# A change to a kernel

A Trainium2 kernel in Tile. Each change is traced through the code before it is run; then its result is given, and at the end why.

## The inputs

From the reference program:

~~~python
D_MODEL = 2048
BATCH = 1
SEQ = 256
DEPTH = 2
N_A = DEPTH // 2
N_B = DEPTH - N_A
A_QK_DIM = 128
A_V_DIM = 2 * A_QK_DIM
A_HEADS = D_MODEL // A_V_DIM
A_WIDTH = A_HEADS * A_V_DIM
B_HEAD_DIM = 128
B_HEADS = D_MODEL // B_HEAD_DIM
B_WIDTH = B_HEADS * B_HEAD_DIM
BLOCK = 128
NEG = -1e30
EPS = 1e-5
DN_ALPHA = (2.0 * DEPTH) ** 0.25
DN_BETA = (8.0 * DEPTH) ** -0.25
DEPTH_2 = 1
GRID_W = 64
CTX_LEN = 256
N_MIXERS = 2
S5_GROUP = 16
S5_GROUPS = D_MODEL // S5_GROUP
S5_STATE = 64
S5_DT_MIN = 0.001
S5_DT_MAX = 0.1
HG_HEADS = 16
HG_DK = D_MODEL // HG_HEADS
HG_DV = D_MODEL // HG_HEADS
HG_CHUNK = 32
MLP_HIDDEN = 4 * D_MODEL
NORM_EPS = 1e-6
_drawn_inputs = setup_inputs
def setup_inputs(seed=0):
    out = dict(first_inputs(seed))
    for name, value in second_inputs(seed + 1).items():
        if name != "x":
            out[name + "_2"] = value
    return out
def setup_inputs(seed=0):
    import zlib
    import numpy as np
    out = dict(_drawn_inputs(seed))
    spreads = {}
    factors = {'b_mod': 5.731,
     'a_lam_q1': 7.892,
     'a_lam_k1': 8.0,
     'a_lam_q2': 8.0,
     'a_lam_k2': 6.597,
     'a_subln_g': 25.873,
     'kv_b_mod': 8.0,
     'ctx_2': 83.456,
     'c_ctx_2': 158.848,
     'norm_mix_pre_2': 3.799,
     'norm_mix_post_2': 4.011,
     'norm_mlp_pre_2': 3.584,
     'norm_mlp_post_2': 4.133,
     's5_a_re_2': 200.0,
     's5_a_im_2': 3.732,
     's5_log_dt_2': 4.764,
     's5_b_re_2': 4.348,
     's5_b_im_2': 4.294,
     's5_c_re_2': 4.315,
     's5_c_im_2': 4.269}
    for name, (base, spread) in spreads.items():
        noise = np.random.default_rng([zlib.crc32(name.encode()), seed]).standard_normal(out[name].shape)
        drawn = base * np.exp(spread * noise) if base else spread * noise
        out[name] = __import__('jax').numpy.asarray(drawn.astype(out[name].dtype))
    for name, factor in factors.items():
        out[name] = (out[name] * factor).astype(out[name].dtype)
    return out
~~~

## The kernel

This version passes the check below. Parts that the changes do not touch are left out, as marked.

~~~python
import itertools
import math
import numpy as np
import concourse.bass as bass
import concourse.tile as tile
from concourse import mybir
from concourse.masks import make_identity
F32 = mybir.dt.float32
F32R = mybir.dt.float32r
I32 = mybir.dt.int32
AF = mybir.ActivationFunctionType
ALU = mybir.AluOpType
# ... lines 13 to 16 left out
T = 256
KT = 16
# ... lines 19 to 32 left out
for _i, _n in enumerate(
    ["c", "c2", "cc"] + [f"bm0_{s}" for s in range(3)] + [f"bm1_{s}" for s in range(3)]
    + [f"bkv_{s}" for s in range(2)] + [f"bm2_{s}" for s in range(6)]
    + ["lg0", "lg1", "lb0", "lb1", "mixpre", "mixpost", "mlppre", "mlppost"]):
    VEC[_n] = _i
NV = len(VEC)
def view(t, off, dims):
    return bass.AP(tensor=t.tensor, offset=t.offset + off,
                   ap=[list(t.ap[0])] + [list(d) for d in dims])
def bc(ap, n):
    return bass.AP(tensor=ap.tensor, offset=ap.offset, ap=[list(d) for d in ap.ap] + [[0, n]])
class K:
    def __init__(self, tc, I, O):
        self.tc, self.nc, self.I, self.O = tc, tc.nc, I, O
# ... lines 47 to 55 left out
    def _split(self):
# ... lines 57 to 59 left out
        raw = self.raw.tile([128, 2048], F32, name=f"w{j}", tag="raw")
        nc.sync.dma_start(raw, self.items[j])
        H, L = [], []
        for s in range(2):
            h = self.hl.tile([128, 8, 128], F32R, name=f"wh{j}_{s}", tag="H")
            l = self.hl.tile([128, 8, 128], F32R, name=f"wl{j}_{s}", tag="L")
            src = raw[:, s * 1024:(s + 1) * 1024].rearrange("p (k c) -> p k c", c=128)
            nc.scalar.copy(h, src)
            nc.vector.tensor_sub(l, src, h)
            H.append(h)
            L.append(l)
        self.ready[j] = (H, L)
# ... lines 72 to 79 left out
    def mm_t(self, a):
        H, L = self.weights()
        ps = self.pj.tile([128, T], F32, name="pj", tag="pj")
        for kt in range(KT):
            h, l = H[kt // 8][:, kt % 8], L[kt // 8][:, kt % 8]
# ... lines 85 to 89 left out
    def mm_n(self, a, half):
        H, L = self.weights()
        if half == 0:
            self.vps = self.pj.tile([128, 2, T], F32, name="pjv", tag="pj")
        ps = self.vps
        for i in range(2):
            s = slice(i * 128, i * 128 + 128)
            for k in range(8):
                aH, aL = a(8 * half + k)
                h = H[k // 4].rearrange("p a c -> p (a c)")[:, (k % 4) * T:(k % 4 + 1) * T]
                l = L[k // 4].rearrange("p a c -> p (a c)")[:, (k % 4) * T:(k % 4 + 1) * T]
                self.nc.tensor.matmul(ps[:, i], aH[:, s], h, start=half == 0 and i == 0 and k == 0, stop=False)
                self.nc.tensor.matmul(ps[:, i], aH[:, s], l, start=False, stop=False)
                self.nc.tensor.matmul(ps[:, i], aL[:, s], h, start=False,
                                      stop=half == 1 and i == 1 and k == 7)
        return ps
    def gemv(self, w, width, seg, c, outs, biases):
# ... lines 107 to 109 left out
        for half in range(2):
            c0 = seg * 2048 + half * 1024
            g = acc = None
            npe = 0
            for ch in range(8):
# ... lines 115 to 118 left out
                if eng == "pe" or nv == 2 or (ch == 7 and g is not None):
                    if g is None:
# ... lines 121 to 127 left out
                else:
                    for s in range(2):
                        cc = self.cv[c][:, ch * 2 + s:ch * 2 + s + 1]
                        if acc is None:
# ... lines 132 to 138 left out
            if g is not None:
                gs = self.t1.tile([128, 256], F32, name="gs", tag="t1")
                nc.scalar.copy(gs, g)
                for b in range(2):
                    nc.tensor.matmul(r[:, b], gs[:, b * 128:b * 128 + 128], self.sel,
                                     start=b == 0, stop=b == 1 and acc is None)
            if acc is not None:
                for kt in range(8):
                    nc.tensor.matmul(r[:, kt % 2, kt // 2, 0:1], acc[:, kt * 128:kt * 128 + 128], self.ones,
                                     start=g is None and kt == 0, stop=kt == 7)
# ... lines 149 to 155 stand in the diff
        next(gen)
        self.bgq.append((name, gen))
    def policy(self, *engines):
        self.pol = itertools.cycle(engines)
    def bg(self, n=1, eng=None):
        for _ in range(n):
            e = eng or next(self.pol)
            if e and self.bgq:
                try:
                    self.bgq[0][1].send(e)
                except StopIteration:
                    self.bgq.pop(0)
    def bg_finish(self, name, eng="pe"):
        while any(n == name for n, _ in self.bgq):
            self.bg(1, eng)
    def rsqrt(self, v):
# ... lines 172 to 176 left out
        for _ in range(3):
# ... lines 178 to 187 left out
    def colsum(self, ps, src, first, last):
        for i in range(2):
            self.nc.tensor.matmul(ps[:, i:i + 1], src[:, i * 128:i * 128 + 128], self.ones,
# ... lines 191 to 199 left out
    def layer_norm_stats(self, z):
# ... lines 201 to 205 left out
        for q in range(4):
            s = slice(4 * q, 4 * q + 4)
            nc.vector.tensor_add(z[:, s], z[:, s], mb[:, None, :].to_broadcast([128, 4, T]))
            sq = self.sq.tile([128, 4, T], F32, name="sq", tag="sq")
            nc.scalar.activation(sq, z[:, s], AF.Square)
            for j in range(4):
                self.colsum(ps, sq[:, j], q == 0 and j == 0, q == 3 and j == 3)
        return self.spread(self.rstd(ps, 1.0 / 2048, LN_EPS))
    def small_bg(self, out, a, b, c, d):
        nc = self.nc
        o1 = self.vt.tile([128, KT], F32, name=out + "s")
        nc.vector.scalar_tensor_tensor(o1, b, 1.0, a, op0=ADD, op1=MUL)
        if c is None:
            return o1, d
        o2 = self.vt.tile([128, KT], F32, name=out + "b")
        nc.vector.scalar_tensor_tensor(o2, b, 1.0, c, op0=ADD, op1=MUL)
        nc.vector.tensor_add(o2, o2, d)
        return o1, o2
    def affine_split(self, src, S, B, dst, rb=None):
        nc = self.nc
        for j in range(KT):
            s, b = S[:, j:j + 1], B[:, j:j + 1]
            u = self.tmp("u")
            if rb is None:
                nc.vector.tensor_scalar(u, src[:, j], s, None, op0=MUL)
            else:
                nc.vector.scalar_tensor_tensor(u, src[:, j], s, rb, op0=MUL, op1=MUL)
            aH, aL = dst(j)
            nc.scalar.activation(aH, u, AF.Identity, bias=b)
            nc.vector.scalar_tensor_tensor(aL, u, b, aH, op0=ADD, op1=SUB)
    def pair(self, name):
        H, L = self.act_tile(F32R, name + "H"), self.act_tile(F32R, name + "L")
        return lambda kt: (H[:, kt], L[:, kt])
# ... lines 239 to 251 left out
            nc.vector.tensor_scalar(n, w, -1.0, None, op0=ADD)
            nc.vector.tensor_mul(q, q, w)
            nc.vector.tensor_add(n, n, q)
        else:
            nc.vector.scalar_tensor_tensor(n, q, 1.0, w, op0=ADD, op1=MUL)
        return n
    def cmul(self, o, a, b, t):
# ... lines 259 to 268 stand in the diff
    def s5_compact(self):
        nc, v = self.nc, self.nc.vector
        scr = self.scr
        s = [scr[:, i] for i in range(32)]
        are, aim, ldt = s[0], s[1], s[2]
        t4 = [s[3], s[4], s[5], s[6]]
        dt = self.s5_exp(ldt, t4)
        x, th = s[7], s[8]
        v.tensor_mul(x, are, dt)
        v.tensor_mul(th, aim, dt)
# ... lines 279 to 286 left out
        nc.scalar.activation(s1, r, AF.Sin)
        nc.scalar.activation(s2, r, AF.Sin, scale=0.5)
        cm = s[14]
        v.scalar_tensor_tensor(cm, s2, -2.0, s2, op0=MUL, op1=MUL)
        dr, di = s[15], s[16]
        v.scalar_tensor_tensor(dr, cm, 1.0, em, op0=ADD, op1=MUL)
# ... lines 293 to 341 stand in the diff
            nc.scalar.copy(a[:, :, 1], cur[0])
# ... lines 343 to 349 stand in the diff
        v = self.nc.vector
        def rep(a):
            return bass.AP(tensor=a.tensor, offset=a.offset,
# ... lines 353 to 367 stand in the diff
            v.tensor_sub(wt[:, :, 0], f[0], f[1])
            self.s5_prod(t, bt[:, :, 0], bt[:, :, 1], lr, li, 1)
            v.tensor_add(wt[:, :, 1], f[0], f[1])
            nc.gpsimd.dma_start(self.d_b[b], wt.rearrange("p g r d x -> p g r (d x)")[:, :, :, 48:80])
            ws = self.s5p.tile([128, 8, 2, 128], F32, name="ws", tag="ws")
            for q in range(4):
                pt = self.m.tile([128, 4, 128], F32, name="wps", tag="m")
                for i in range(4):
                    gi, ri = q * 2 + i // 2, i % 2
                    nc.tensor.transpose(pt[:, i], wt[:, gi, ri].rearrange("p d x -> p (d x)"), self.idn)
                nc.scalar.copy(ws[:, 2 * q:2 * q + 2].rearrange("p g r x -> p (g r) x"), pt)
            nc.gpsimd.dma_start(self.d_w[b], ws.rearrange("p g r x -> p (g r x)"))
            yield
    def s5_outputs_table(self, W):
        nc, v = self.nc, self.nc.vector
# ... lines 383 to 399 stand in the diff
            nc.scalar.copy(vt[:, :, :, 144:160], cg[:, :, 1])
# ... lines 401 to 406 stand in the diff
            kk = self.m.tile([128, 4, 2, 64], F32, name="kps", tag="m")
            for i in range(4):
                for d in range(2):
                    for ri in range(2):
                        for g2 in range(2):
                            rows = slice(64 * g2, 64 * g2 + 64)
                            nc.tensor.matmul(kk[64 * g2:64 * g2 + 16, i, d], bb[rows, i, ri, 16 * d:16 * d + 16],
                                             vt[rows, i, ri, 96 * d:96 * d + 64], start=ri == 0, stop=ri == 1)
            for g2 in range(2):
                o = slice(64 * g2, 64 * g2 + 16)
                k2 = kk[o].rearrange("p g d (k h) -> p g d k h", h=16)
                nc.scalar.copy(z[o, :, 3:7], k2[:, :, 0])
                nc.scalar.copy(z[o, :, 0:3], k2[:, :, 1, 0:3])
                idb = self.idn[o, o]
                v.tensor_mul(dg[o], bc(self.dcol[o, 4 * hb:4 * hb + 4], 16),
# ... lines 422 to 439 stand in the diff
        o2 = self.m.tile([128, 8, 64], F32, name="o2", tag="m")
        for g in range(8):
            nc.tensor.transpose(o2[:, g], uc[:, g].rearrange("p a b -> p (a b)"), self.idn[:64, :64])
        nc.scalar.copy(dst, o2)
    def chunk_inputs(self, w, U, q, evac):
        nc = self.nc
        inc = [self.m.tile([128, 4, 2, 64], F32, name="inc", tag="m") for _ in range(2)]
        for i in range(4):
            gi = q * 4 + i
            for ri in range(2):
                for g2 in range(2):
                    for d in range(2):
                        rows = slice(64 * d, 64 * d + 64)
                        cols = slice(64 * g2, 64 * g2 + 64)
                        nc.tensor.matmul(inc[d][cols, i, ri], w[rows, gi, ri, cols], U(g2)[rows, gi],
# ... lines 455 to 457 left out
    def run(self):
        tc, nc, I = self.tc, self.nc, self.I
        from contextlib import ExitStack
        with ExitStack() as es:
# ... lines 462 to 465 left out
            self.d_m = dp.tile([8, 128, 512], F32, name="d_m")
            self.d_b = dp.tile([8, 128, 8, 2, 32], F32, name="d_b")
            self.d_lv = dp.tile([8, 128, 128], F32, name="d_lv")
            self.d_pw = dp.tile([128, 12, 256], F32, name="d_pw")
            self.cp = pool("consts", 1)
            self.vt = pool("vecs", 1)
            self.sm = pool("small", 6)
            self.raw = pool("raw", 4)
            self.t1 = pool("t1", 5)
            self.ga = pool("ga", 1)
            self.sq = pool("sq", 1)
            self.pj = pool("pj", 3, space=PSUM)
            self.m = pool("m", 5, space=PSUM)
# ... lines 479 to 487 stand in the diff
            self.mk = [mod(f"mk_{i}") for i in range(2)]
            self.m2 = [mod(f"m2_{i}") for i in range(6)]
# ... lines 490 to 505 stand in the diff
            items += [I["kv_k"][j] for j in range(16)] + [I["kv_v"][j] for j in range(16)]
            items += [I["b_in"][h + 16 * i] for h in range(16) for i in range(2)]
            items += [I["b_out"][j] for j in range(16)]
            self.n_l1 = len(items)
            items += [I["glu"][j + 16 * i] for j in range(16) for i in range(2)]
            self.n_s5 = len(items)
            for q in range(4):
                items += [I["mlp_in"][q * 16 + j] for j in range(16)]
                items += [I["mlp_out"][q, j] for j in range(16)]
# ... lines 515 to 520 stand in the diff
            with tc.tile_pool(name="kv", bufs=32) as self.kv, tc.tile_pool(name="act1", bufs=3) as self.act, \
                    tc.tile_pool(name="hl1", bufs=6) as self.hl:
                self.layer1()
            with tc.tile_pool(name="s5s", bufs=2) as self.sp, tc.tile_pool(name="s5u", bufs=1) as self.up, \
                    tc.tile_pool(name="hl2", bufs=4) as self.hl:
                self.s5_mix()
            with tc.tile_pool(name="act3", bufs=5) as self.act, tc.tile_pool(name="hl3", bufs=6) as self.hl:
                self.mlp()
    def V(self, n):
        i = VEC[n] * KT
        return self.vecs[:, i:i + KT]
    def consts(self):
        nc, I = self.nc, self.I
        cp = self.cp
        self.vecs = cp.tile([128, NV * KT], F32, name="vecs")
        nc.sync.dma_start(self.vecs, I["vecs"])
        lam = cp.tile([128, 6], F32, name="lam")
        nc.sync.dma_start(lam, I["lam"])
        self.subg = cp.tile([128, 2], F32, name="subg")
        self.dcol = cp.tile([128, 64], F32, name="dcol")
        nc.sync.dma_start(self.dcol, I["s5d"])
        self.bf = cp.tile([16, 1], F32, name="bf")
        nc.sync.dma_start(self.bf, I["bf"])
# ... lines 544 to 552 left out
        cs = cp.tile([128, 3 * KT], F32, name="csilu")
        nc.scalar.activation(th, self.vecs[:, 0:3 * KT], AF.Tanh, scale=0.5)
        nc.vector.scalar_tensor_tensor(cs, th, 1.0, self.vecs[:, 0:3 * KT], op0=ADD, op1=MUL)
        nc.vector.tensor_scalar(cs, cs, 0.5, None, op0=MUL)
        for i, n in enumerate(("c", "c2", "cc")):
            self.cv[n] = cs[:, i * KT:(i + 1) * KT]
        for n in ("c", "c2"):
# ... lines 560 to 562 left out
            if n == "c2":
# ... lines 564 to 577 left out
        self.dm = cp.tile([128, 384], F32, name="dm")
        ji = self.sq.tile([128, 384], I32, name="ji", tag="sq")
        nc.gpsimd.iota(ji[:, 0:128], pattern=[[1, 128]], base=0, channel_multiplier=-1)
        nc.gpsimd.iota(ji[:, 128:384], pattern=[[1, 256]], base=-128, channel_multiplier=-1)
        nc.vector.tensor_copy(self.dm, ji)
        fut = self.ga.tile([128, 384], F32, name="fut", tag="gacc")
        nc.vector.tensor_scalar(fut, self.dm, 0.5, -1e30, op0=ALU.is_gt, op1=MUL)
        nc.vector.tensor_add(self.dm, self.dm, fut)
    def a_order(self):
        o = []
        for h in range(8):
            for base in (16, 0, 32, 48):
                o += [base + 2 * h, base + 2 * h + 1]
# ... lines 591 to 607 stand in the diff
        m0 = self.m0
        s1 = self.vt.tile([128, KT], F32, name="s1_0")
        nc.vector.tensor_scalar(s1, m0[1], 1.0, None, op0=ADD)
        self.upto(self.n_l0)
        self.prefetch(2)
        h_ = self.pair("h")
        self.affine_split(self.x, s1, m0[0], h_)
# ... lines 615 to 624 left out
        def scores(h, i):
            slope = 2.0 ** (-8.0 * (h + 1) / 8)
            n = 128 * (i + 1)
            ps = self.m.tile([128, 2, n], F32, name="sc", tag="m")
# ... lines 629 to 632 left out
            for c in range(2):
                nc.vector.scalar_tensor_tensor(pp[:, c], self.dm[:, off:off + n], slope, ps[:, c], op0=MUL, op1=ADD)
# ... lines 635 to 645 left out
        def trans():
# ... lines 647 to 650 left out
            nc.scalar.copy(aT, ps)
        def pv():
            ps = self.m.tile([128, 2, T], F32, name="pv", tag="m")
            for e in range(2):
                es = slice(e * 128, e * 128 + 128)
# ... lines 656 to 658 left out
            nc.scalar.copy(o, ps)
# ... lines 660 to 670 left out
        def gate(h):
            rb = self.spread(st["r"])
            for e in range(2):
                j = 2 * h + e
                f = self.tmp("of")
                nc.vector.tensor_mul(f, o[:, e], rb)
                aH, aL = o_(j)
                nc.scalar.copy(aH, f)
                nc.vector.tensor_sub(aL, f, aH)
# ... lines 680 to 687 stand in the diff
                ps = self.mm_t(h_)
                if i == 0 and prev is not None:
                    trans()
                nc.scalar.copy(kT[:, i], ps)
                step()
            if prev is not None:
                pv()
            for i in range(2):
                ps = self.mm_t(h_)
                nc.scalar.mul(qT[:, i], ps, QS)
                if prev is not None:
# ... lines 699 to 703 left out
                step()
            for i in range(2):
                ps = self.mm_n(h_, i)
                if i:
                    nc.scalar.copy(v, ps)
                scores(h, i)
                step()
            for i in range(2):
# ... lines 712 to 715 left out
                step()
# ... lines 717 to 722 left out
        self.bg_finish("m0_2")
        self.out_norm(o_, m0[2])
    def out_norm(self, o_, gate):
# ... lines 726 to 728 left out
        for j in range(KT):
# ... lines 730 to 735 left out
            self.bg()
        self.colsum(self.zsum, z[:, KT - 1], False, True)
    def layer1(self):
        nc, V = self.nc, self.V
        z = self.x
        for i in (1, 0):
            self.bg_finish(f"mk_{i}")
        self.upto(self.n_l1)
        self.prefetch(2)
        S, B = self.small_bg("lk", V("lg0"), self.mk[1], V("lb0"), self.mk[0])
# ... lines 746 to 749 left out
        nc.gpsimd.dma_start(wz, self.I["wz"])
        wzH = self.t1.tile([128, KT, 16], F32R, name="wzH", tag="t1")
        wzL = self.t1.tile([128, KT, 16], F32R, name="wzL", tag="t1")
        nc.scalar.copy(wzH, wz)
# ... lines 754 to 760 left out
        for j in range(KT):
            nc.vector.scalar_tensor_tensor(z[:, j], z[:, j], V("lg0")[:, j:j + 1], rb, op0=MUL, op1=MUL)
            nc.scalar.activation(z[:, j], z[:, j], AF.Identity, bias=V("lb0")[:, j:j + 1])
# ... lines 764 to 773 left out
        nc.vector.tensor_tensor_scan(F, self.ones[:16].to_broadcast([16, T]), fa, 0.0, op0=MUL, op1=ADD)
        nid = self.cp.tile([16, 16], F32, name="nid")
        nc.vector.tensor_scalar(nid, self.idn[:16, :16], -1.0, None, op0=MUL)
        fp = self.m.tile([128, 2, 16], F32, name="fp", tag="m")
        for i in range(2):
            nc.tensor.transpose(fp[:, i], F[:, i * 128:i * 128 + 128], self.idn[:16, :16])
# ... lines 780 to 787 stand in the diff
                t = self.kv.tile([128, T], F32, name=f"k{j}", tag="kv")
                nc.scalar.copy(t, ps)
                kT.append(t)
            else:
                ps = self.mm_n(k_, j % 2)
                if j % 2:
                    for h in range(2):
# ... lines 795 to 808 stand in the diff
        nc.vector.tensor_scalar(s1, self.m1[1], 1.0, None, op0=ADD)
        h_ = self.pair("h1")
        self.affine_split(self.x, s1, self.m1[0], h_)
        mask = self.dm
        nc.vector.tensor_scalar(mask, mask, -1e29, -1e30, op0=ALU.is_lt, op1=MUL)
        ws = self.ga.tile([128, 1280], F32, name="ws1", tag="ws1")
# ... lines 815 to 818 left out
        def scores(h):
# ... lines 820 to 827 left out
            for i in range(2):
                r = slice(128 * i, 256 * i + 128)
# ... lines 830 to 834 left out
            for i in range(2):
                r = slice(128 * i, 256 * i + 128)
                nc.vector.tensor_scalar(a[:, r], a[:, r], r2[:, i:i + 1], None, op0=MUL)
        def trans():
# ... lines 839 to 841 left out
            nc.scalar.copy(aT, ps)
        def pv(h):
            ps = self.m.tile([128, T], F32, name="pv1", tag="m")
            nc.tensor.matmul(ps[:, 0:128], v[h][:, 0], aT[:, 0:128], start=True, stop=True)
            nc.tensor.matmul(ps[:, 128:256], v[h][:, 0], aT[:, 128:256], start=True, stop=False)
            nc.tensor.matmul(ps[:, 128:256], v[h][:, 1], aT[:, 256:384], start=False, stop=True)
            f = self.tmp("of1")
            nc.vector.scalar_tensor_tensor(f, ps, 0.5, sg, op0=MUL, op1=MUL)
            aH = self.kv.tile([128, T], F32R, name=f"oH{h}", tag="kv")
            aL = self.kv.tile([128, T], F32R, name=f"oL{h}", tag="kv")
# ... lines 852 to 866 stand in the diff
            t = self.tmp("tg1")
            nc.scalar.activation(t, ps, AF.Tanh, scale=0.5)
# ... lines 869 to 878 stand in the diff
        self.bg_finish("m1_2")
        self.out_norm(lambda kt: o[kt], self.m1[2])
        rb = self.layer_norm_stats(z)
        ps = self.m.tile([128, 2], F32, name="rs1", tag="m")
        for j in range(KT):
            nc.vector.scalar_tensor_tensor(z[:, j], z[:, j], V("lg1")[:, j:j + 1], rb, op0=MUL, op1=MUL)
            nc.scalar.activation(z[:, j], z[:, j], AF.Identity, bias=V("lb1")[:, j:j + 1])
            sq = self.tmp("xsq")
            nc.scalar.activation(sq, z[:, j], AF.Square)
            self.colsum(ps, sq, j == 0, j == KT - 1)
        self.rb = self.spread(self.rstd(ps, 1.0 / 2048, RMS_EPS))
    def ctx_states(self, S, B):
        nc, v = self.nc, self.nc.vector
        sx = self.act.tile([128, 4096], F32, name="ctx_ws", tag="act")
        U = sx[:, 0:1024].rearrange("p (g a c) -> p g a c", g=2, a=8)
        inc = sx[:, 1024:2048].rearrange("p (g r c) -> p g r c", r=2, c=64)
        t1, t2 = sx[:, 2048:2560], sx[:, 2560:3072]
        pw = sx[:, 3072:3456].rearrange("p (l b c) -> p l b c", l=6, b=2)
        flat = inc.rearrange("p g r c -> p (g r) c")
        for b in range(8):
            w = self.raw.tile([128, 8, 2, 128], F32, name="wc", tag="raw")
            nc.sync.dma_start(w.rearrange("p g r x -> p (g r x)"), self.d_w[b])
            nc.gpsimd.dma_start(pw.rearrange("p l b c -> p (l b) c"), self.d_pw[:, :, 32 * b:32 * b + 32])
            for g2 in range(2):
                j = 8 * g2 + b
                u = self.tmp("uc_u")
                nc.gpsimd.dma_start(u, self.I["ctx"][:, j])
                v.scalar_tensor_tensor(u, u, S[:, j:j + 1], self.rbc, op0=MUL, op1=MUL)
                nc.scalar.activation(u, u, AF.Identity, bias=B[:, j:j + 1])
                self.to_chunks(u, U[:, g2])
            yield
            for q in range(2):
                def evac(d, ps):
                    dst = inc.rearrange("p (g d) r c -> p g d r c", d=2)[:, :, d]
                    nc.scalar.copy(dst, ps if d == 0 else view(ps, 63, [[128, 4], [64, 2], [-1, 64]]))
                self.chunk_inputs(w, lambda g2: U[:, g2], q, evac)
                n = 64
                rows = slice(16 * q, 16 * q + 16)
                for lev in range(6):
                    n //= 2
                    A, Bm = bc(pw[:, lev, 0, rows], n), bc(pw[:, lev, 1, rows], n)
                    x1 = t1[:, 0:16 * n].rearrange("p (g c) -> p g c", c=n)
                    x2 = t2[:, 0:16 * n].rearrange("p (g c) -> p g c", c=n)
                    v.tensor_mul(x1, flat[:, :, 0:2 * n:2], A)
                    v.tensor_mul(x2.rearrange("p (g r) c -> p g r c", r=2),
                                 view(inc, 64, [[128, 8], [-64, 2], [2, n]]),
                                 Bm.rearrange("p (g r) c -> p g r c", r=2))
                    v.tensor_add(x1, x1, flat[:, :, 1:2 * n:2])
                    v.tensor_add(flat[:, :, 0:n], x1, x2)
                g = 8 * b + 4 * q
                v.tensor_copy(self.s0[:, g:g + 4].rearrange("p g d r -> p (g d) r"), inc[:, :, :, 0])
                yield
    def s5_mix(self):
        nc, V = self.nc, self.V
        v = nc.vector
        x, rb = self.x, self.rb
        S = [self.sp.tile([128, 32, 2, 2, 64], F32, name=f"S{i}", tag="S") for i in range(2)]
        U = self.up.tile([128, 128, 64], F32, name="U")
        S1, B1 = self.small_bg("p1", V("mixpre"), self.m2[1], None, self.m2[0])
        self.policy("pe")
        st = self.ga.tile([128, 8, 128], F32, name="scan_t", tag="ws1")
        nc.gpsimd.dma_start(st[:, 4:8].rearrange("p a b -> p (a b)").rearrange("p (b c) -> p b c", b=2),
                            self.d_pw[:, 0:2])
        A = st[:, 4:6].rearrange("p a b -> p (a b)").rearrange("p (g d r) -> p g d r", d=2, r=2)
        Bm = st[:, 6:8].rearrange("p a b -> p (a b)").rearrange("p (g d r) -> p g d r", d=2, r=2)
        for hf in range(2):
            for j in [4 * hf + i for i in range(4)] + [8 + 4 * hf + i for i in range(4)]:
# ... lines 946 to 952 stand in the diff
                for q in range(2):
                    gi = 8 * (b - 4 * hf) + 4 * q
                    def evac(d, ps):
                        if d == 0:
                            nc.scalar.copy(S[hf][:, gi:gi + 4, 0, :, 1:64], ps[:, :, :, 0:63])
                        else:
                            nc.scalar.copy(S[hf][:, gi:gi + 4, 1, :, 0:63], ps[:, :, :, 1:64])
                    self.chunk_inputs(w, lambda g2: U[:, 64 * g2 + 8 * b:64 * g2 + 8 * b + 8], q, evac)
            nc.scalar.copy(S[hf][:, :, 0, :, 0], self.s0[:, 32 * hf:32 * hf + 32, 0])
            nc.scalar.copy(S[hf][:, :, 1, :, 63], self.s0[:, 32 * hf:32 * hf + 32, 1])
        def state(hf, c, swap=False):
            dims = [[256, 32], [128 + 63 - 2 * c, 2], [-64 if swap else 64, 2]]
            return view(S[hf], c + (64 if swap else 0), dims)
# ... lines 966 to 971 left out
        for group in order:
            gs = [(hf, c, slice(32 * hf, 32 * hf + 32)) for hf, c in group]
# ... lines 974 to 980 left out
        self.bg(24)
        zR = [None, None]
        z_ = lambda kt: (zR[kt % 8 // 4][:, kt // 8, kt % 4, 0], zR[kt % 8 // 4][:, kt // 8, kt % 4, 1])
        for hf in range(2):
            zz = []
            for b in range(4 * hf, 4 * hf + 4):
# ... lines 987 to 989 left out
                nc.sync.dma_start(mt.rearrange("p a b -> p (a b)"), self.d_m[b])
                y = self.m.tile([128, 4, 8, 16], F32, name="y5", tag="m")
                for i in range(8):
                    gi = 8 * b + i
                    gl = gi - 32 * hf
                    for k in range(5):
                        for g2 in range(2):
                            rows = slice(64 * g2, 64 * g2 + 64)
                            o = y[rows, :, i]
                            if k == 0:
                                l, r = U[rows, 64 * g2 + gi], mt[rows, i]
# ... lines 1001 to 1004 left out
                y2 = self.sq.tile([128, 4, 8, 16], F32, name="y2", tag="sq")
                z = self.hl.tile([128, 4, 8, 16], F32, name="zz", tag="H")
# ... lines 1007 to 1011 left out
                zz.append(z)
            zR[hf] = self.zp(hf)
            for b in range(4 * hf, 4 * hf + 4):
                for g2 in range(2):
                    rows = slice(64 * g2, 64 * g2 + 64)
                    zt = self.m.tile([128, 64, 4], F32, name="zt", tag="m")
                    for t in range(4):
                        nc.tensor.transpose(zt[:, :, t], zz[b - 4 * hf][rows, t].rearrange("p g h -> p (g h)"),
                                            self.idn[rows, rows])
                    ztf = zt.rearrange("p c t -> p (c t)")
                    aH, aL = z_(8 * g2 + b)
# ... lines 1023 to 1025 left out
        self.policy("pe", None)
        y = U.rearrange("p g c -> p (g c)")[:, 0:4096].rearrange("p (j t) -> p j t", j=KT)
        ss = self.m.tile([128, 2], F32, name="ys", tag="m")
        pend = None
        for j in range(KT):
            pa = self.mm_t(z_)
            af = self.tmp("ga")
            nc.scalar.copy(af, pa)
            self.bg()
            pg = self.mm_t(z_)
            if pend is not None:
# ... lines 1037 to 1040 left out
            sq = self.tmp("ysq")
            nc.scalar.activation(sq, y[:, j], AF.Square)
            pend = sq
            self.bg()
        self.colsum(ss, pend, False, True)
        for i in (2, 4, 3):
            self.bg_finish(f"m2_{i}")
        rb = self.spread(self.rstd(ss, 0.25 / 2048, RMS_EPS))
        gs = self.vt.tile([128, KT], F32, name="gs1")
        v.scalar_tensor_tensor(gs, self.m2[2], 0.5, V("mixpost"), op0=MUL, op1=MUL)
        ss2 = self.m.tile([128, 2], F32, name="ys2", tag="m")
        for j in range(KT):
            v.scalar_tensor_tensor(y[:, j], y[:, j], gs[:, j:j + 1], rb, op0=MUL, op1=MUL)
            v.tensor_add(x[:, j], x[:, j], y[:, j])
            sq = self.tmp("ysq")
            nc.scalar.activation(sq, x[:, j], AF.Square)
            self.colsum(ss2, sq, j == 0, j == KT - 1)
# ... lines 1058 to 1060 left out
    def mlp(self):
        nc, V = self.nc, self.V
# ... lines 1063 to 1066 left out
        S2, B2 = self.small_bg("p2", V("mlppre"), self.m2[4], None, self.m2[3])
# ... lines 1068 to 1072 left out
        self.policy("dve", None, None)
        pend = None
        for q in range(4):
            for j in range(KT):
# ... lines 1077 to 1082 left out
                nc.scalar.copy(aH, f)
                v.tensor_sub(aL, f, aH)
                self.bg()
            for j in range(KT):
                ps = self.mm_t(d_)
                if q == 0:
                    nc.scalar.copy(acc[:, j], ps)
                else:
                    v.tensor_add(acc[:, j], acc[:, j], ps)
                if q == 3:
                    if pend is not None:
                        self.colsum(ss3, pend, j == 1, False)
                    sq = self.tmp("msq")
                    nc.scalar.activation(sq, acc[:, j], AF.Square)
                    pend = sq
                self.bg()
        self.colsum(ss3, pend, False, True)
        self.bg_finish("m2_5")
        rb = self.spread(self.rstd(ss3, 1.0 / 2048, RMS_EPS))
        gs2 = self.vt.tile([128, KT], F32, name="gs2")
        v.tensor_mul(gs2, self.m2[5], V("mlppost"))
# ... lines 1104 to 1108 left out
    def rms_rb(self, x, eps):
        ps = self.m.tile([128, 2], F32, name="rs", tag="m")
        for q in range(4):
            sq = self.sq.tile([128, 4, T], F32, name="sq", tag="sq")
            self.nc.scalar.activation(sq, x[:, 4 * q:4 * q + 4], AF.Square)
            for j in range(4):
                self.colsum(ps, sq[:, j], q == 0 and j == 0, q == 3 and j == 3)
# ... lines 1116 to 1128 left out
def _layout(i):
    a = {n: np.asarray(v) for n, v in i.items() if not n.startswith("hg_")}
    o = {}
    v = {"c": a["c"][0], "c2": a["c_2"][0], "cc": a["c_ctx_2"]}
    for s in range(3):
        v[f"bm0_{s}"] = a["b_mod"][0, s * 2048:(s + 1) * 2048]
        v[f"bm1_{s}"] = a["b_mod"][1, s * 2048:(s + 1) * 2048]
    for s in range(2):
        v[f"bkv_{s}"] = a["kv_b_mod"][s * 2048:(s + 1) * 2048]
        v[f"lg{s}"] = a["ln_g"][s]
        v[f"lb{s}"] = a["ln_b"][s]
    for s in range(6):
        v[f"bm2_{s}"] = a["b_mod_2"][0, s * 2048:(s + 1) * 2048]
    v["mixpre"], v["mixpost"] = a["norm_mix_pre_2"][0], a["norm_mix_post_2"][0]
# ... lines 1143 to 1152 left out
    o["ctx"] = _tr(a["ctx_2"][0])
# ... lines 1154 to 1172 left out
    o["s5b"] = np.stack([gb(a["s5_b_re_2"][0]), gb(a["s5_b_im_2"][0])], axis=2)
    o["s5c"] = np.stack([gc(a["s5_c_re_2"][0]), gc(a["s5_c_im_2"][0])], axis=2)
# ... lines 1175 to 1191 left out
~~~

## The check

Each version is built for the chip and then run in the instruction-level simulator with its race detector on. The run must end, and the outputs must be finite and agree with the reference within bounds. A version can fail by a data race, a semaphore race, a deadlock, NaN or inf, wrong values, a read of memory that it has not written, or a refusal by the build. The simulator fills memory that was never written with NaN and refuses most reads of bytes that still belong to an earlier tile. Tile gives a tile its slot at its first write; tiles of one tag take their slots in the order in which the code first writes them, while other ready work may be reordered; a deadlock over slots is found when the kernel is built. The race detector takes semaphore waits and drains, with what follows from them, as order. Queue order serves between TensorE's matmuls and transposes, except in the row-tile case below; on another engine it does not order a compute instruction's write after an earlier compute instruction's read, whatever the distance. It also counts as data races, when nothing orders them, two engines on one PSUM bank and 32-partition quadrant, reads included; two matmuls from different row tiles of one tiling mode into one bank and quadrant; and two Pool instructions in which different Q7 cores both read or both write the same 16 partitions, the cores being counted from each operand's start partition. A wait on an engine's compute instruction covers its earlier compute instructions. Most reads of SBUF or PSUM bytes last written under another tensor's name are refused, padding included.

## Change 1, to the kernel above

~~~diff
--- before.py
+++ after.py
@@ -149,7 +149,7 @@
             for i in range(nv):
                 for b in range(2):
                     nc.vector.tensor_add(view(outs[i], half * 8 + b, [[2, 4]]), r[:, b, :, i],
-                                         view(biases[i], half * 8 + b, [[2, 4]]))
+                                         view(self.V(biases[i]), half * 8 + b, [[2, 4]]))
             if half == 0:
                 eng = yield
     def bg_add(self, name, gen):
@@ -259,10 +259,10 @@
         v = self.nc.vector
         v.tensor_mul(t[0], a[0], b[0])
         v.tensor_mul(t[1], a[1], b[1])
+        v.tensor_mul(t[2], a[0], b[1])
+        v.tensor_mul(t[3], a[1], b[0])
         v.tensor_sub(o[0], t[0], t[1])
-        v.tensor_mul(t[0], a[0], b[1])
-        v.tensor_mul(t[1], a[1], b[0])
-        v.tensor_add(o[1], t[0], t[1])
+        v.tensor_add(o[1], t[2], t[3])
     def s5_load(self):
         self.scr = self.act.tile([128, 32, 128], F32, name="scr", tag="act")
         self.nc.sync.dma_start(self.scr[:, 0:3], self.I["s5a"])
@@ -293,49 +293,52 @@
         v.tensor_add(dr, dr, cm)
         v.scalar_tensor_tensor(di, em, 1.0, s1, op0=ADD, op1=MUL)
         den = s[17]
-        ta, tb = s[18], s[19]
+        sc4 = (s[3], s[4], s[5], s[18])
+        ta, tb, t2, t3 = sc4
         v.tensor_mul(ta, are, are)
         v.tensor_mul(tb, aim, aim)
+        v.tensor_mul(t2, dr, are)
         v.tensor_add(den, ta, tb)
+        v.tensor_mul(t3, di, aim)
         v.reciprocal(den, den)
-        v.tensor_mul(ta, dr, are)
-        v.tensor_mul(tb, di, aim)
-        v.tensor_add(ta, ta, tb)
-        v.tensor_mul(s[20], ta, den)
         v.tensor_mul(ta, di, are)
         v.tensor_mul(tb, dr, aim)
+        v.tensor_add(t2, t2, t3)
         v.tensor_sub(ta, ta, tb)
+        v.tensor_mul(s[20], t2, den)
         v.tensor_mul(s[21], ta, den)
         l1 = (s[22], di)
         v.tensor_scalar(s[22], dr, 1.0, None, op0=ADD)
         l2, l3, l4 = (s[23], s[24]), (s[25], s[26]), (s[27], s[28])
         w0 = (s[20], s[21])
-        self.cmul(l2, l1, l1, (ta, tb))
-        self.cmul(l3, l2, l1, (ta, tb))
-        self.cmul(l4, l2, l2, (ta, tb))
-        lw = self.act.tile([128, 2, 64, 2, 4], F32, name="lw", tag="act")
-        lv = self.act.tile([128, 8, 2, 8, 2, 4], F32, name="lv", tag="act")
-        wk = (s[29], s[30])
-        for kk, l in ((0, None), (1, l1), (2, l2), (3, l3), (4, l4)):
-            if kk == 0:
-                cur = w0
-            elif kk < 4:
-                self.cmul(wk, w0, l, (ta, tb))
-                cur = wk
+        self.cmul(l2, l1, l1, sc4)
+        self.pack = self.act.tile([128, 4096], F32, name="s5pack", tag="act")
+        lw = self.pack[:, 0:1024].rearrange("p (i g d s) -> p i g d s", i=2, g=64, d=2)
+        self.cmul(l3, l2, l1, sc4)
+        for kk, l in ((0, None), (1, l1), (2, l2), (3, l3)):
+            cur = w0
+            if kk:
+                cur = (s[17 + 2 * (kk % 2)], s[29 + kk % 2])
+                self.cmul(cur, w0, l, sc4)
             for i in range(2):
-                if kk < 4:
-                    src = cur[i].rearrange("p (g d) -> p g d", d=2)
-                    nc.scalar.copy(lw[:, i, :, 0, 3 - kk], src[:, :, 0])
-                    nc.scalar.copy(lw[:, i, :, 1, kk], src[:, :, 1])
-                if kk:
-                    src = l[i].rearrange("p (b g d) -> p b g d", d=2, g=8)
-                    nc.scalar.copy(lv[:, :, i, :, 0, kk - 1], src[:, :, :, 0])
-                    nc.scalar.copy(lv[:, :, i, :, 1, 4 - kk], src[:, :, :, 1])
-        self.lw = lw
+                src = cur[i].rearrange("p (g d) -> p g d", d=2)
+                nc.scalar.copy(lw[:, i, :, 0, 3 - kk], src[:, :, 0])
+                nc.scalar.copy(lw[:, i, :, 1, kk], src[:, :, 1])
+        self.cmul(l4, l2, l2, sc4)
+        self.lw, self.pows = lw, (l1, l2, l3, l4)
+    def s5_powers(self):
+        nc = self.nc
+        s = [self.scr[:, i] for i in range(32)]
+        lv = self.pack[:, 1024:2048].rearrange("p (b i g d s) -> p b i g d s", b=8, i=2, g=8, d=2)
+        for kk, l in enumerate(self.pows):
+            for i in range(2):
+                src = l[i].rearrange("p (b g d) -> p b g d", d=2, g=8)
+                nc.scalar.copy(lv[:, :, i, :, 0, kk], src[:, :, :, 0])
+                nc.scalar.copy(lv[:, :, i, :, 1, 3 - kk], src[:, :, :, 1])
         for b in range(8):
             nc.gpsimd.dma_start(self.d_lv[b], lv[:, b].rearrange("p i g d s -> p (i g d s)"))
         pw = self.act.tile([128, 6, 2, 128, 2], F32, name="pw", tag="act")
-        cur, nxt = l4, (s[29], s[30])
+        cur, nxt = self.pows[3], (s[29], s[30])
         for lev in range(6):
             a, b = pw[:, lev, 0], pw[:, lev, 1]
             nc.scalar.copy(a[:, :, 0], cur[0])
@@ -343,7 +346,7 @@
             nc.scalar.mul(b[:, :, 0], cur[1], -1.0)
             nc.scalar.copy(b[:, :, 1], cur[1])
             if lev < 5:
-                self.cmul(nxt, cur, cur, (ta, tb))
+                self.cmul(nxt, cur, cur, [s[i] for i in (3, 4, 5, 18)])
                 cur, nxt = nxt, cur
         nc.gpsimd.dma_start(self.d_pw, pw.rearrange("p a b c d -> p (a b) (c d)"))
     def s5_prod(self, t, xr, xi, lr, li, part):
@@ -353,15 +356,14 @@
                            ap=[list(a.ap[0]), list(a.ap[1]), [0, 4], list(a.ap[2])])
         v.tensor_mul(t[0], rep(xr), bc(li if part else lr, 16))
         v.tensor_mul(t[1], rep(xi), bc(lr if part else li, 16))
-    def s5_inputs_table(self):
+    def s5_inputs_table(self, bts):
         nc, v = self.nc, self.nc.vector
-        tt = self.act.tile([128, 2, 16, 4, 16], F32, name="s5t", tag="act")
+        tt = self.pack[:, 2048:4096].rearrange("p (i a s h) -> p i a s h", i=2, s=4, h=16)
         t = [tt[:, i] for i in range(2)]
         f = [x.rearrange("p (g d) s h -> p g d (s h)", d=2) for x in t]
         for b in range(8):
             gd = slice(16 * b, 16 * b + 16)
-            bt = self.s5p.tile([128, 16, 2, 16], F32, name="s5b", tag="s5b")
-            nc.gpsimd.dma_start(bt, self.I["s5b"][:, gd])
+            bt = bts[:, gd]
             wt = self.s5p.tile([128, 8, 2, 2, 64], F32, name="wt", tag="wt")
             lr, li = [self.lw[:, i].rearrange("p g d s -> p (g d) s")[:, gd] for i in range(2)]
             self.s5_prod(t, bt[:, :, 0], bt[:, :, 1], lr, li, 0)
@@ -383,17 +385,23 @@
         t = [W[:, i * 512:i * 512 + 512].rearrange("p (a s h) -> p a s h", s=4, h=16) for i in range(2)]
         f = [x.rearrange("p (g d) s h -> p g (d s h)", d=2) for x in t]
         vt = W[:, 1024:2304].rearrange("p (g r x) -> p g r x", g=4, r=2)
-        c = W[:, 2304:2560].rearrange("p (a r h) -> p a r h", r=2, h=16)
-        l = W[:, 2560:2624].rearrange("p (i a s) -> p i a s", i=2, s=4)
-        bb = W[:, 2624:2880].rearrange("p (g r x) -> p g r x", g=4, r=2)
-        z = W[:, 2880:3328].rearrange("p (g k h) -> p g k h", g=4, k=7)
-        dg = W[:, 3328:3392].rearrange("p (g h) -> p g h", g=4)
+        cs, ls, bs = [], [], []
+        for i in range(2):
+            o = 2304 + 576 * i
+            cs.append(W[:, o:o + 256].rearrange("p (a r h) -> p a r h", r=2, h=16))
+            ls.append(W[:, o + 256:o + 320].rearrange("p (i a s) -> p i a s", i=2, s=4))
+            bs.append(W[:, o + 320:o + 576].rearrange("p (g r x) -> p g r x", g=4, r=2))
+        z = W[:, 3456:3904].rearrange("p (g k h) -> p g k h", g=4, k=7)
+        dg = W[:, 3904:3968].rearrange("p (g h) -> p g h", g=4)
+        def load(hb):
+            b, q = hb // 2, hb % 2
+            nc.sync.dma_start(cs[q], self.I["s5c"][:, 8 * hb:8 * hb + 8])
+            nc.sync.dma_start(ls[q], self.d_lv[b].rearrange("p (i a s) -> p i a s", i=2, s=4)[:, :, 8 * q:8 * q + 8])
+            nc.sync.dma_start(bs[q], self.d_b[b, :, 4 * q:4 * q + 4])
+        load(0)
         for hb in range(16):
             b, q = hb // 2, hb % 2
-            gd = slice(8 * hb, 8 * hb + 8)
-            nc.gpsimd.dma_start(c, self.I["s5c"][:, gd])
-            nc.gpsimd.dma_start(l, self.d_lv[b].rearrange("p (i a s) -> p i a s", i=2, s=4)[:, :, 8 * q:8 * q + 8])
-            nc.gpsimd.dma_start(bb, self.d_b[b, :, 4 * q:4 * q + 4])
+            c, l, bb = cs[q], ls[q], bs[q]
             nc.scalar.mul(c[:, :, 1], c[:, :, 1], -1.0)
             cg = c.rearrange("p (g d) r h -> p g d r h", d=2)
             nc.scalar.copy(vt[:, :, :, 0:16], cg[:, :, 0])
@@ -401,6 +409,8 @@
             self.s5_prod(t, c[:, :, 0], c[:, :, 1], l[:, 0], l[:, 1], 0)
             v.tensor_add(vt[:, :, 0, 16:144], f[0], f[1])
             yield
+            if hb < 15:
+                load(hb + 1)
             self.s5_prod(t, c[:, :, 0], c[:, :, 1], l[:, 0], l[:, 1], 1)
             v.tensor_sub(vt[:, :, 1, 16:144], f[1], f[0])
             nc.gpsimd.dma_start(self.d_v[b, :, 4 * q:4 * q + 4], vt[:, :, :, 16:144])
@@ -422,18 +432,19 @@
                              bass.AP(tensor=idb.tensor, offset=idb.offset, ap=[list(idb.ap[0]), [0, 4], [1, 16]]))
                 v.tensor_add(dg[o], dg[o], k2[:, :, 1, 3])
                 v.tensor_add(z[o, :, 3], z[o, :, 3], dg[o])
+                zz = z[o]
+                dm = self.d_m[b, 64 * g2:64 * g2 + 64, 256 * q:256 * q + 256]
                 for tau in range(4):
-                    r = 64 * g2 + 16 * tau
-                    nc.gpsimd.dma_start(
-                        self.d_m[b, r:r + 16].rearrange("p (g x) -> p g x", g=8)[:, 4 * q:4 * q + 4],
-                        z[o, :, 3 - tau:7 - tau].rearrange("p g t h -> p g (t h)"))
+                    nc.gpsimd.dma_start(dm[16 * tau:16 * tau + 16].rearrange("p (g x) -> p g x", g=4),
+                                        zz[:, :, 3 - tau:7 - tau].rearrange("p g t h -> p g (t h)"))
             yield
-    def to_chunks(self, u, dst):
+    def to_chunks(self, u, dst, uc=None):
         nc = self.nc
         o1 = self.m.tile([64, 8, 4, 16], F32, name="o1", tag="m")
         for tau in range(4):
             nc.tensor.transpose(o1[:, :, tau], u.rearrange("p (c t) -> p t c", t=4)[:, tau], self.idn)
-        uc = self.sq.tile([64, 8, 2, 64], F32, name="uc", tag="sq")
+        if uc is None:
+            uc = self.sq.tile([64, 8, 2, 64], F32, name="uc", tag="sq")
         src = o1.rearrange("p g t h -> p g (t h)")
         nc.scalar.copy(uc, bass.AP(tensor=src.tensor, offset=src.offset,
                                    ap=[list(src.ap[0]), list(src.ap[1]), [0, 2], list(src.ap[2])]))
@@ -479,9 +490,7 @@
             xr = pool("xres", 1)
             es.enter_context(tc.manual_schedule())
             self.bgq = []
-            self.consts()
             self.x = xr.tile([128, KT, T], F32, name="xres")
-            V = self.V
             mod = lambda n: self.vt.tile([128, KT], F32, name=n)
             self.m0 = [mod(f"m0_{i}") for i in range(3)]
             self.m1 = [mod(f"m1_{i}") for i in range(3)]
@@ -490,16 +499,16 @@
             self.mc = [mod(f"mc_{i}") for i in range(2)]
             w0, w1, wk, w2 = I["w_mod0"], I["w_mod1"], I["w_kvmod"], I["w_mod2"]
             for i in (1, 0, 2):
-                self.bg_add(f"m0_{i}", self.gemv(w0, 6144, i, "c", [self.m0[i]], [V(f"bm0_{i}")]))
+                self.bg_add(f"m0_{i}", self.gemv(w0, 6144, i, "c", [self.m0[i]], [f"bm0_{i}"]))
             for i in (1, 0):
-                self.bg_add(f"mk_{i}", self.gemv(wk, 4096, i, "c", [self.mk[i]], [V(f"bkv_{i}")]))
+                self.bg_add(f"mk_{i}", self.gemv(wk, 4096, i, "c", [self.mk[i]], [f"bkv_{i}"]))
             for i in (1, 0):
                 self.bg_add(f"mc_{i}", self.gemv(w2, 12288, i, "c2", [self.m2[i], self.mc[i]],
-                                                 [V(f"bm2_{i}"), V(f"bm2_{i}")]))
+                                                 [f"bm2_{i}", f"bm2_{i}"]))
             for i in (1, 0, 2):
-                self.bg_add(f"m1_{i}", self.gemv(w1, 6144, i, "c", [self.m1[i]], [V(f"bm1_{i}")]))
+                self.bg_add(f"m1_{i}", self.gemv(w1, 6144, i, "c", [self.m1[i]], [f"bm1_{i}"]))
             for i in (2, 4, 3, 5):
-                self.bg_add(f"m2_{i}", self.gemv(w2, 12288, i, "c2", [self.m2[i]], [V(f"bm2_{i}")]))
+                self.bg_add(f"m2_{i}", self.gemv(w2, 12288, i, "c2", [self.m2[i]], [f"bm2_{i}"]))
             items = [I["a_v"][j - 32] if 32 <= j < 48 else I["a_in"][j] for j in self.a_order()]
             items += [I["a_out"][j] for j in range(16)]
             self.n_l0 = len(items)
@@ -515,6 +524,8 @@
             self.n_all = len(items)
             self.stream_init(items)
             with tc.tile_pool(name="act0", bufs=5) as self.act, tc.tile_pool(name="s5p", bufs=2) as self.s5p:
+                self.s5_load()
+                self.consts()
                 self.startup()
             with tc.tile_pool(name="act", bufs=5) as self.act, tc.tile_pool(name="hl0", bufs=6) as self.hl:
                 self.layer0()
@@ -591,17 +602,20 @@
         return o
     def startup(self):
         nc, I = self.nc, self.I
-        self.s5_load()
         self.policy("pe")
+        bt = self.act.tile([128, 128, 2, 16], F32, name="s5b", tag="act")
+        nc.scalar.dma_start(bt, I["s5b"])
         self.bg(4)
         self.s5_compact()
         cx = self.act_tile(name="cx")
-        nc.gpsimd.dma_start(cx, I["ctx"])
+        nc.scalar.dma_start(cx, I["ctx"])
+        nc.scalar.dma_start(self.x, I["x"])
+        for b, _ in enumerate(self.s5_inputs_table(bt)):
+            self.bg(4)
+            if b == 5:
+                self.s5_powers()
         rb = self.rms_rb(cx, RMS_EPS)
         nc.scalar.copy(self.rbc, rb)
-        nc.gpsimd.dma_start(self.x, I["x"])
-        for _ in self.s5_inputs_table():
-            self.bg(4)
         self.bg_finish("m0_0")
     def layer0(self):
         nc, V = self.nc, self.V
@@ -680,8 +694,9 @@
         def step():
             if oo[1] is None and next(gen, 0) == 0:
                 oo[1] = self.act.tile([128, 2, 8, T], F32R, name="o2", tag="act")
+                self.policy("dve", "pe", "dve", None)
             self.bg()
-        self.policy("dve", "pe", None)
+        self.policy("pe")
         prev = None
         for h in range(8):
             for i in range(2):
@@ -780,8 +795,17 @@
         FT = self.cp.tile([128, 2, 16], F32, name="FT")
         nc.vector.tensor_copy(FT, fp)
         kT, v = [], []
-        self.policy("pe", "pe", None)
-        ctx = None
+        self.policy("pe")
+        ctx = []
+        def start_ctx():
+            Sc, Bc = self.small_bg("sc", V("mixpre"), self.mc[1], None, self.mc[0])
+            ctx.append(self.ctx_states(Sc, Bc))
+        def step():
+            if not ctx and all(n not in ("mc_0", "mc_1") for n, _ in self.bgq):
+                start_ctx()
+            if ctx:
+                next(ctx[0], None)
+            self.bg()
         for j in range(32):
             if j < 16:
                 ps = self.mm_t(k_)
@@ -795,14 +819,7 @@
                         t = self.kv.tile([128, 2, 128], F32, name=f"v{j - 17 + h}", tag="kv")
                         nc.scalar.copy(t, ps[:, :, h * 128:h * 128 + 128])
                         v.append(t)
-            if ctx is None and all(n not in ("mc_0", "mc_1") for n, _ in self.bgq):
-                Sc, Bc = self.small_bg("sc", V("mixpre"), self.mc[1], None, self.mc[0])
-                ctx = self.ctx_states(Sc, Bc)
-            if ctx is not None:
-                next(ctx, None)
-            self.bg()
-        for i in (1, 0):
-            self.bg_finish(f"mc_{i}")
+            step()
         for i in (1, 0):
             self.bg_finish(f"m1_{i}")
         s1 = self.vt.tile([128, KT], F32, name="s1_1")
@@ -852,15 +869,13 @@
             nc.scalar.copy(aH, f)
             nc.vector.tensor_sub(aL, f, aH)
             o.append((aH, aL))
-        self.policy("pe", "dve", None)
+        self.policy("pe")
         for h in range(16):
             ps = self.mm_t(h_)
             nc.scalar.mul(qT, ps, QS)
             if h:
                 trans()
-            if ctx is not None:
-                next(ctx, None)
-            self.bg()
+            step()
             ps = self.mm_t(h_)
             if h:
                 pv(h - 1)
@@ -869,10 +884,9 @@
             nc.vector.scalar_tensor_tensor(sg, t, 1.0, ps, op0=ADD, op1=MUL)
             scores(h)
             self.bg()
-        if ctx is None:
-            Sc, Bc = self.small_bg("sc", V("mixpre"), self.mc[1], None, self.mc[0])
-            ctx = self.ctx_states(Sc, Bc)
-        for _ in ctx:
+        if not ctx:
+            start_ctx()
+        for _ in ctx[0]:
             pass
         trans()
         pv(15)
@@ -946,7 +960,8 @@
                 u = self.tmp("u5")
                 v.scalar_tensor_tensor(u, x[:, j], S1[:, j:j + 1], rb, op0=MUL, op1=MUL)
                 nc.scalar.activation(u, u, AF.Identity, bias=B1[:, j:j + 1])
-                self.to_chunks(u, U[:, 8 * j:8 * j + 8])
+                uc = self.hl.tile([64, 8, 2, 64], F32, name="uc2", tag="H")
+                self.to_chunks(u, U[:, 8 * j:8 * j + 8], uc)
             for b in range(4 * hf, 4 * hf + 4):
                 w = self.raw.tile([128, 8, 2, 128], F32, name="wl", tag="raw")
                 nc.sync.dma_start(w.rearrange("p g r x -> p (g r x)"), self.d_w[b])
~~~

### Trace

1. Hunks in order.
   - gemv: biases become names, resolved by `self.V(biases[i])` at use.
   - cmul: four scratch rows instead of two, sub and add moved to the end.
   - s5_compact: scratch is `sc4` = rows 3, 4, 5, 18 of `scr`; `lw` moves into a 4096-word `self.pack` (tag act); powers split off into `s5_powers`.
   - s5_inputs_table: scratch in `pack[:, 2048:4096]`, input sliced from one whole tile `bts`.
   - s5_outputs_table: c, l, bb double-buffered in W and loaded on the sync queue; z, dg move up; the `d_m` slice is rewritten.
   - to_chunks: optional `uc`; s5_mix passes a tile of tag H.
   - run and startup: consts after the `bg_add` calls and after `s5_load`; three loads on the scalar queue; `rms_rb(cx)` after the table.
   - layer0 and layer1: background policies; ctx started and stepped through `step()`, `bg_finish("mc_*")` dropped.

2. Biases and the move of consts. `bg_add` runs `next(gen)` before `self.vecs` exists. Does a generator touch `vecs` or `self.cv` before its first yield? The visible uses, `self.cv[c]` and `self.V(biases[i])`, are inside the half and chunk loops. Lines 107 to 109 are left out. The visible `eng = yield` runs only after a whole half, yet `eng` is needed at ch 0, so an earlier yield has to stand in unseen lines. The first `send` comes from `self.bg(4)` in startup, after `self.consts()`. On the printed lines the names resolve in time, and `view(self.V(...))` gives the same AP as before. `V = self.V` has no remaining user in the printed part of `run`.

3. cmul. All products are formed before `o[0]` or `o[1]` is written: t0 = a0b0, t1 = a1b1, t2 = a0b1, t3 = a1b0. That is the complex product, and it even tolerates o equal to a. Both printed kinds of caller pass four rows: `sc4` and `[s[i] for i in (3, 4, 5, 18)]`. Closed.

4. Scratch aliasing in s5_compact. Rows 3 to 5 were `t4` of `s5_exp`; could dt or em still live there? dt's last printed uses are the products for x and th. em's last use is `v.scalar_tensor_tensor(di, em, 1.0, s1, ...)`, which precedes the first write of `ta`. After that the reads are of are (row 0), aim (1), dr (15), di (16) and den (17). By hand: t2 = dr·are, t3 = di·aim, ta = di·are, tb = dr·aim; s20 = (t2+t3)·den and s21 = (ta−tb)·den. `den` is summed before `ta` and `tb` are rewritten. The values match the old code.

5. The kk loop. kk=1: cur = rows 19 and 30; kk=2: rows 17 and 29; kk=3: rows 19 and 30 again. Row 17 (den) is dead after s21, row 19 is no longer `tb`, and neither is in `sc4`. l1 = 22, 16; l2 = 23, 24; l3 = 25, 26; l4 = 27, 28; w0 = 20, 21: no overlap. l3 is written before kk=3 reads it. The kk=3 rewrite of rows 19 and 30 follows ScalarE's copies from kk=1; these are tile accesses, which Tile orders with semaphores.

6. The pack layout. lw needs 2·64·2·4 = 1024 words at 0:1024; lv 8·2·8·2·4 = 1024 at 1024:2048; the scratch 2·16·4·16 = 2048 at 2048:4096. They are disjoint and fill 4096. The lv index: the old kk 1..4 wrote kk−1 and 4−kk; the new kk 0..3 writes kk and 3−kk. Same places. In `s5_powers`, `cur` starts at rows 27, 28 and `nxt` at 29, 30; the swap overwrites l4 only after the lv copies and its own level-0 copies. Row 30's old contents were consumed in `s5_compact`.

7. Slots of tag act in act0 (bufs=5). First writes in order: scr, s5b, s5pack, cx, pw. That is five tiles for five slots, so none waits for a release. `s5b` is 128·2·16 = 4096 words, the same 16 KiB as scr's 32·128. s5p loses its s5b tag. `s5_powers` runs when b == 5 of 0..7, inside the pool. No slot cycle.

8. The scalar-queue loads. s5b, cx and x go on a queue that the Trainium skill lists as HWDGE, with no transpose, cast or accumulate among them as far as the printed F32 tiles and the former calls show. `bts[:, gd]` at b=7 is 112:128, in range. `rms_rb(cx)` and `self.rbc` still precede their reader in `ctx_states`.

9. W in the outputs table. Bank 0: c 2304:2560, l 2560:2624, bb 2624:2880. Bank 1: 2880:3136, 3136:3200, 3200:3456. z is 3456:3904 and dg 3904:3968. Does W hold 3968 words? Its allocation is left out; nothing printed contradicts a 16 KiB act tile.
   Order: `load(0)`; at hb=0 after the yield `load(1)` fills bank 1; at hb=1 `load(2)` refills bank 0 although hb=0's matmuls read its bb. Those reads are earlier in the trace, so the WAR wait points backwards. At hb=7 `load(8)` takes b=4, q=0. At hb=15 `hb < 15` stops it. `c[:, :, 1]` is negated in place once per load. d_lv and d_b were written in startup under the same DRAM tile names, so the sync reads depend on those DMAs. A sync wait may delay weight loads, but it waits only on earlier work.

10. d_m. Old: rows 64·g2+16·tau, g=8 view, groups 4q..4q+3, so columns 256q to 256q+255. New: the same rows and columns cut first, then g=4, x=64. Source `zz[:, :, 3-tau:7-tau]` is the same window of z. Equal.

11. `uc2` under tag H. hl2 has 4 slots. uc2 is 8·2·64 = 1024 words on 64 partitions, no more than wh's 8·128. Could prefetched weights hold H slots and starve it? The later loop keeps four `zz` tiles, `b - 4 * hf` from 0 to 3, in the same tag before any is transposed. Glu weights held from before that would already starve zz, so no H slot is held at that point in the passing kernel. Each uc2 is written whole by one ScalarE copy, read by eight transposes and released. Sixteen uses over four slots proceed.

12. layer1's ctx. Is mc complete when `step()` starts ctx? The test demands that neither mc name is in `bgq`. The queue is FIFO with mc before m1, so `bg_finish("m1_1")` and `bg_finish("m1_0")` drain mc; at h=0 of the second loop ctx starts at the latest. `act1` has 3 slots: the k pair plus ctx_ws, or the h1 pair plus ctx_ws. h1 reuses slots whose last k_ readers are in the first loop, so a late or early start fits. In `step()` the generator's `inc`, o1 and o2 follow `trans()`, whose PSUM tile is already copied by ScalarE; this is the same point at which the old loop stepped ctx. The raw tile `wc` stays held over two yields as before.

13. Policies. "pe" only makes gemv keep `g` and leave `acc` None. Then r gets start at b == 0 and stop at b == 1, since `acc is None`. A switch inside a half to "dve" gives both; ch 7 is forced to PE, and r ends at kt == 7. The layer0 switch occurs on the 33rd step (32 yields), the same step that allocates o2, at head 4; `gate(4)` comes later. `bgq` empty is guarded by `if e and self.bgq`.

14. Weighing. No printed line shows a fault. The riskiest new accesses are the bank refills by `load(hb + 1)` and the H-tag uc2; the first is closed by the `hb % 2` alternation with backward-pointing waits, the second by the four zz tiles that already need every H slot. What remains is W's unseen size and the generator's unseen head. The forecast is a pass.

Verdict before the run: it passes the check (chance of passing: 88 in 100).

### Result

The version passed the check.

## Why change 1 passed

A near version deadlocked:

~~~text
DeadlockException: Deadlock detected!
Tile lv_794 (needed by I-795, InstTensorCopy from kernel.py::335) is waiting for a slot of tag 'act' of pool 'act0' (bufs=5); all of that tag's slots are held by cx_322, lw_275, s5b_170, s5t_325, scr_118.
Tile graw_990 (needed by I-991, InstDMACopy from kernel.py::116) is waiting for a slot of tag 'raw' of pool 'raw' (bufs=4); all of that tag's slots are held by graw_909, graw_919, graw_929, graw_939.
If the tiles on a line above must be live at the same time, raise bufs= for their tag or give some of them another tag.
  line 1201, in kernel: with tile.TileContext(nc) as tc:
~~~

From that version to this one:

~~~diff
--- before.py
+++ after.py
@@ -313,5 +313,6 @@
         w0 = (s[20], s[21])
         self.cmul(l2, l1, l1, sc4)
-        lw = self.act.tile([128, 2, 64, 2, 4], F32, name="lw", tag="act")
+        self.pack = self.act.tile([128, 4096], F32, name="s5pack", tag="act")
+        lw = self.pack[:, 0:1024].rearrange("p (i g d s) -> p i g d s", i=2, g=64, d=2)
         self.cmul(l3, l2, l1, sc4)
         for kk, l in ((0, None), (1, l1), (2, l2), (3, l3)):
@@ -329,5 +330,5 @@
         nc = self.nc
         s = [self.scr[:, i] for i in range(32)]
-        lv = self.act.tile([128, 8, 2, 8, 2, 4], F32, name="lv", tag="act")
+        lv = self.pack[:, 1024:2048].rearrange("p (b i g d s) -> p b i g d s", b=8, i=2, g=8, d=2)
         for kk, l in enumerate(self.pows):
             for i in range(2):
@@ -358,5 +359,5 @@
     def s5_inputs_table(self, bts):
         nc, v = self.nc, self.nc.vector
-        tt = self.act.tile([128, 2, 16, 4, 16], F32, name="s5t", tag="act")
+        tt = self.pack[:, 2048:4096].rearrange("p (i a s h) -> p i a s h", i=2, s=4, h=16)
         t = [tt[:, i] for i in range(2)]
         f = [x.rearrange("p (g d) s h -> p g d (s h)", d=2) for x in t]
~~~

The place that could most easily have broken is tag `act` of pool `act0`, which has `bufs=5`. The rule, given by the check and seen at work in the message, is that a tile takes a slot at its first write and the build fails if none can come free.

In the near version `lw`, `lv` and `s5t` were separate tiles beside `scr`, `s5b` and `cx`. `lv` is first written in `s5_powers`, at `b == 5` of the table loop. None of the five holders can be released there: the copies into `lv` and later into `pw` read rows of `scr`; `bts`, `self.lw` and the scratch `tt` are used up to b = 7; `cx` is read only by `rms_rb(cx)` after the loop. So `lv` waits on tiles whose last readers come later in the code; its line in the message names the same five holders. The `graw` line on tag `raw` is likely a consequence; the message does not say why its four slots are held.

Now `self.pack = self.act.tile([128, 4096], F32, name="s5pack", tag="act")` holds all three: 1024 + 1024 + 2048 = 4096 words, in disjoint slices. The tag sees `scr`, `s5b`, `s5pack`, `cx`, `pw`: five tiles, five slots, no wait.

On a chip. No chip run of this version is shown, and a pass in the simulator leaves that open.

The trace in hindsight. The forecast was right. Step 7 decided it: five first writes for five slots, with step 6 showing that the slices 0:1024, 1024:2048 and 2048:4096 do not overlap. Step 7 took `cx` to be of tag `act` although `act_tile` is left out; the near version's message lists `cx_322` there. Step 2 rested on a yield in left-out lines, step 9 on the unseen size of W, and step 11 on unseen prefetch, inferring free H slots from the four `zz` tiles. The pass settles these three doubts.

To carry over. When a change moves work into a loop or delays a tile's last reader, list every tile of that pool's tag in order of first write and count those still to be read at each one. Slices of one tile need one slot, but those that must be live at the same time must be shown to be disjoint.
